# A change to a kernel

A Trainium2 kernel in raw Bass. Each change is traced through the code before it is run; then its result is given, and at the end why.

## The inputs

From the reference program:

~~~python
D_MODEL = 1024
BATCH = 1
SEQ = 128
DEPTH = 2
DEC_BATCH = 1
DEC_SEQ = 256
PAST_LEN = 128
GRID_W = 64
N_MIXERS = 2
N_HY = (DEPTH + 1) // 2
N_RG = DEPTH // 2
HY_ORDER = 2
HY_SHORT = 3
FILTER_BANDS = 16
FILTER_EMB = 1 + 2 * FILTER_BANDS
FILTER_HIDDEN = 64
FILTER_EPS = 1e-6
MIN_DECAY = math.log(1e-2) / 0.3
MAX_DECAY = math.log(1e-2) / 1.5
D_RNN = D_MODEL
RG_BLOCK = 256
RG_NBLOCKS = D_RNN // RG_BLOCK
RG_CONV = 4
RG_C = 8.0
N_EXPERTS = 16
N_GROUPS = 4
EXPERTS_PER_GROUP = N_EXPERTS // N_GROUPS
TOP_K = 2
D_EXPERT = 1024
MOE_BLOCK = 128
NORM_EPS = 1e-6
kernel_name = 'hybrid_hyena_rglru_moe_diffusion_step'
~~~

The reference program's inputs, by name, type and shape:

~~~text
x_prompt: float32 [1, 128, 1024]
x_sample: float32 [1, 256, 1024]
state_rglru: float32 [1, 1, 2, 1024]
c: float32 [1, 1024]
c_ctx: float32 [1024]
ada_w: float32 [2, 1024, 6144]
ada_b: float32 [2, 6144]
norm_mix: float32 [2, 1024]
norm_moe: float32 [2, 1024]
norm_final: float32 [1024]
hy_w_in: float32 [1, 1024, 3072]
hy_b_in: float32 [1, 3072]
hy_conv_w: float32 [1, 3, 3072]
hy_conv_b: float32 [1, 3072]
hy_f_w1: float32 [1, 33, 64]
hy_f_b1: float32 [1, 64]
hy_f_freq: float32 [1, 64]
hy_f_w2: float32 [1, 64, 64]
hy_f_b2: float32 [1, 64]
hy_f_w3: float32 [1, 64, 4096]
hy_f_skip: float32 [1, 2, 1024]
hy_w_out: float32 [1, 1024, 1024]
hy_b_out: float32 [1, 1024]
rg_w_in: float32 [1, 1024, 2048]
rg_b_in: float32 [1, 2048]
rg_conv_w: float32 [1, 4, 1024]
rg_conv_b: float32 [1, 1024]
rg_wa: float32 [1, 2, 4, 256, 256]
rg_ba: float32 [1, 2, 1024]
rg_wx: float32 [1, 2, 4, 256, 256]
rg_bx: float32 [1, 2, 1024]
rg_lambda: float32 [1, 2, 1024]
rg_w_out: float32 [1, 1024, 1024]
rg_b_out: float32 [1, 1024]
router_w: float32 [1024, 16]
router_bias: float32 [16]
moe_w1: float32 [2, 16, 1024, 1024]
moe_w3: float32 [2, 16, 1024, 1024]
moe_w2: float32 [2, 16, 1024, 1024]
~~~

## The kernel

This version passes the check below. Parts that the changes do not touch are left out, as marked.

~~~python
from contextlib import ExitStack
import collections
import math
import numpy as np
import concourse.bass as bass
from concourse import mybir
F32 = mybir.dt.float32
I32 = mybir.dt.int32
ALU = mybir.AluOpType
ACT = mybir.ActivationFunctionType
AX = mybir.AxisListType.X
P = 128
D = 1024
KD = D // P
CTX, LAT, GRID = 128, 256, 64
N = CTX + LAT
NT = N // P
TILES = ((0,), (1, 2))
HALF = 512
LAYERS, NE, NG = 2, 16, 4
SLOTS = 10
UNROLL = 2
WORDS = 4096
# ... lines 24 to 26 left out
BASE = 64
EXTRA = 32
NX = (N - BASE) // EXTRA
# ... lines 30 to 39 left out
BA, BX, ST, NMIX, NMOE = 0, 16, 32, 48, 64
# ... lines 41 to 51 left out
def constants():
# ... lines 53 to 65 left out
    for name, n in (("lat", LAT), ("ctx", CTX)):
        k = np.arange(n) if n == CTX else np.concatenate([np.arange(0, n, 2), np.arange(n - 1, 0, -2)])
        sign = (-1.0) ** k
        at = np.pi * (2 * k[None, :] + 1) * (2 * np.arange(n)[:, None] + 1) / (4 * n)
        plus, minus = np.cos(at) + sign * np.sin(at), np.cos(at) - sign * np.sin(at)
        half = n // 2
        both = np.stack([plus[:half], minus[:half]])
# ... lines 73 to 76 left out
        at = np.pi * (2 * k[None, :] + 1) * filter_times(n)[:, None] / (2 * n)
# ... lines 78 to 94 left out
    def __init__(self, engine, sem, base=0):
        self.engine, self.sem, self.base, self.n = engine, sem, base, 0
# ... lines 97 to 99 left out
        self.engine.wait_ge(self.sem, self.base + self.n)
PER = dict(sq=8, ss_mm=1, rms=1, rinv=1, rb_mm=1, nrm=8, hT_act=BY_ACT, hT_dve=KD - BY_ACT, ada_mm=12, o_mm=8, x_upd=8,
           rt_mm=3, rt_ev=1, rt_exp=1, rt_max=1, rt_mask=1, tok_mm=6, tok=6, route=1, pick=18, gpick=16,
           xT_mm=16, xT=16, w1_mm=16, w13_mm=16, sig=16, hid=16, gpT_mm=8, gpT=8, hidT_mm=16, hidT=16, w2_mm=16, yo=16,
# ... lines 104 to 119 stand in the diff
ADA = LAYERS * 24
X_AT, A_AT, FIRST_AT = (0, 1), (2, 3, 14), (2, 3, 14, 7, 8, 9, 0, 1)
K_AT, W_AT = 4 * PIECE, 10 * PIECE
ACC_AT = 15 * PIECE
# ... lines 124 to 133 left out
def plan():
    used, where = collections.Counter(), {}
    def take(key, slot, n=1):
        where[key] = (slot, used[slot] + 1)
        used[slot] += n
    for kind, n in stream():
        at = FIRST_AT[n] if kind == "ada" and n < 8 else A_AT[(n - 8) % 3] if kind == "ada" else \
# ... lines 141 to 150 left out
        for slot in range(SLOTS):
# ... lines 152 to 170 left out
    for u, (engine, key) in enumerate(order):
# ... lines 172 to 175 left out
def program(nc, A, y_prompt, y_sample, new_state):
    where, (pool, pool_order, pool_count) = plan(), pool_plan()
    with ExitStack() as ctx:
# ... lines 179 to 181 left out
        def S(name):
            if name not in sems:
                sems[name] = ctx.enter_context(nc.semaphore(name))
            return sems[name]
        halves = sb("halves", [P, SLOTS * WORDS])
        ring = halves[:, 0:SLOTS * WORDS].rearrange("p (s w) -> p s w", s=SLOTS)
# ... lines 188 to 192 left out
        RG = sb("RG", [P, HALF])[:, :]
# ... lines 194 to 200 left out
        VT = sb("VT", [P, 4, P])
# ... lines 202 to 204 left out
        small = sb("small", [P, 100])
        PS = ctx.enter_context(nc.psum_tensor("PS", [P, 8, HALF], F32))
        passes = small[0:1, 96:97]
# ... lines 208 to 249 left out
        counts_i = misc[0:1, 860:860 + 2 * NE].bitcast(I32)
        def cut(region, at, n):
            return region[:, at:at + n]
        pick = stack[:, 0, :].rearrange("p (t r) -> p t r", t=NT)
        gpick = cut(hT, 192, NT * P).rearrange("p (t r) -> p t r", t=NT)
        xT = cut(hT, 576, 2 * HALF).rearrange("p (i c m) -> p i c m", i=2, m=P)
        gpT = cut(hT, 1600, N)
        hid = cut(hT, 1984, HALF)
        hidT = cut(hT, 2496, HALF).rearrange("p (c m) -> p c m", m=P)
        yo = (cut(misc, 0, HALF), RG)
# ... lines 260 to 263 left out
        Xpick = cut(misc, 1088, NT * EXTRA).rearrange("p (t r) -> p t r", t=NT)
        Xgpick = cut(misc, 1184, NT * P).rearrange("p (t r) -> p t r", t=NT)
        Xxg = cut(misc, 1568, 256)
        XxT = cut(misc, 1824, 256).rearrange("p (c m) -> p c m", m=P)
        XgpT = cut(misc, 2080, N)
        Xhid = cut(misc, 2464, 256)
        XhidT = cut(pre[:, :, :].rearrange("p a n -> p (a n)"), 0, 256).rearrange("p (c m) -> p c m", m=P)
        Xyo = cut(misc, 2720, 256)
# ... lines 272 to 281 left out
        def _(sp):
            def load(key, src, dst, *released):
                for sem, value in released:
                    sp.wait_ge(S(sem), value)
                sp.dma_start(dst, src).then_inc(S(f"w_ready{where[key][0]}"), 16)
            def k8(slot):
                return ring[:, slot, :].rearrange("p (k n) -> p k n", k=8)
            def k4(slot):
                return ring[:, slot, :].rearrange("p (k n) -> p k n", k=4)
            sp.dma_start(hT[0:64, 640:1216], A["filter_in"]).then_inc(S("f_in"), 16)
            ada = [A["ada_w"][l].rearrange("(k p) n -> p k n", p=P) for l in range(LAYERS)]
            w_in = [A[name][0].rearrange("(k p) n -> p k n", p=P) for name in ("hy_w_in", "rg_w_in")]
            w_out = [A[name][0].rearrange("(k p) n -> p k n", p=P) for name in ("hy_w_out", "rg_w_out")]
            def columns(src, q):
                return src[:, :, q * HALF:(q + 1) * HALF]
# ... lines 297 to 299 left out
            sp.dma_start(xc[:, :, :], A["x"]).then_inc(S("x_in"), 16)
            def k_piece(key, k):
                at = int(where[key][0][5:]) * PIECE
                return halves[:, at:at + PIECE].rearrange("p (k n) -> p k n", k=k)
            for kind, n in stream():
                key = (kind, n)
                if kind == "ada":
                    if n >= 8:
                        sp.wait_ge(S("ada_mm"), n - 7 if n < 11 else n - 2)
                    k, g = n % 8, n % 24 // 8
                    sp.dma_start(k_piece(key, 1), ada[n // 24][:, k:k + 1, PIECE * g:PIECE * g + PIECE]) \
                        .then_inc(S(where[key][0]), 16)
                elif kind == "in":
                    if n < 2:
                        sp.wait_ge(S("ada_mm"), 7 + n)
                    else:
                        sp.wait_ge(S("in_mm0"), 2 * n - 2)
                    sp.dma_start(k_piece(key, 8), w_in[0][:, :, 256 * n:256 * n + 256]).then_inc(S(where[key][0]), 16)
                else:
                    if n < 3:
                        sp.wait_ge(S("ada_mm"), ADA)
# ... lines 321 to 334 stand in the diff
                def expert(c, e):
                    name, half = order[c]
                    n = w[name].shape[2] // 2
                    return w[name][:, l * NE:(l + 1) * NE][:, bass.ds(e, 1), n * half:n * half + n, :]
                def load_expert(c, r, e, *released):
# ... lines 340 to 349 stand in the diff
                        load_expert(c, r, e, ("w1_mm", before("w1_mm", l) + e - 1), ("x_w1_mm", X_BEGUN + passes))
# ... lines 351 to 358 stand in the diff
                    load_expert(3, 0, 0, ("pl_mm", pool["y", 2, 3][0] + 1))
                    load_expert(4, 0, 0, ("pl_mm", pool["y", 3, 3][0] + 1))
                    load_expert(5, 0, 0, ("z_done", UNITS))
                    load_expert(0, 1, 1, ("Y", NT * UNITS))
                    load_expert(0, 0, 0, ("o_mm", 8))
                    load_expert(1, 0, 0, ("o_mm", 8))
# ... lines 365 to 371 stand in the diff
                    load_expert(0, 0, 0, ("rg_done", 6))
                    load_expert(2, 0, 0, ("in_mm1", 12))
                    load_expert(3, 0, 0, ("in_mm1", 16))
                    load_expert(0, 1, 1, ("rg_done", 8))
                    load_expert(4, 0, 0, ("o_mm", 16))
                    load_expert(5, 0, 0, ("o_mm", 16))
# ... lines 378 to 392 stand in the diff
            a = nc.scalar
            act.dma_start(VT[:, :, :], A["vectors"]).then_inc(S("v_in"), 16)
            act.dma_start(cst[:, 0:NEARLY], A["cst"][:, 0:NEARLY]).then_inc(S("ones_in"), 16)
            act.dma_start(window, A["window"]).then_inc(S("win_in"), 16)
# ... lines 397 to 401 left out
            a.activation(pre[:, 0, 0:16], cond, ACT.Sigmoid).then_inc(S("c_sig"), 1)
            def emptied(key, dst):
                u = pool[key][0]
                act.wait_ge(S("pl_mm"), u + 1)
                a.activation(dst, PS[:, 3 + u % 5, 0:dst.shape[1]], ACT.Copy).then_inc(S("pl_act"), 1)
# ... lines 407 to 425 left out
            a.activation(stack[64:P, 1, :], stack[64:P, 0, :], ACT.Copy, scale=-1.0).then_inc(S("f_stack"), 1)
# ... lines 427 to 439 left out
            def table(function):
                a.activation(small[:, 99:100], eps, function).then_inc(S("table"), 1)
            def norm(tag, sem, value):
                if tag:
                    table(ACT.Sqrt)
# ... lines 445 to 450 stand in the diff
                        e = group * UNROLL + r
                        extra = act.value_load(counts_i[0:1, bass.ds(e, 1)], min_val=0, max_val=NX)
# ... lines 453 to 484 stand in the diff
                        emptied(("K", i, ft, r), spec[i][r][:, ft, :])
            def filter_abs(i):
                act.wait_ge(S("pl_dve"), pool["rows", i, NT - 1, 1][2])
                if i:
# ... lines 489 to 491 left out
            def ada_rows(g):
# ... lines 493 to 495 left out
                a.activation(RG, PS[:, 2, :], ACT.Copy).then_inc(S("rows_ev"), 1)
# ... lines 497 to 618 left out
            for l in range(LAYERS):
# ... lines 620 to 625 left out
                def token_tile(i):
                    act.wait_ge(S("tok_mm"), before("tok_mm", l) + i + 1)
                    a.activation(h[:, i // 2, i % 2 * HALF:i % 2 * HALF + HALF].rearrange("p (k c) -> p k c", k=4),
                                 PS[:, 2 + i, :].rearrange("p (c k) -> p k c", k=4), ACT.Copy).then_inc(S("tok"), 1)
                table(ACT.Exp)
                act.wait_ge(S("rt_mm"), before("rt_mm", l) + 1)
                a.activation(pre[:, 0, :], PS[:, 0, 0:N], ACT.Copy).then_inc(S("rt_ev"), 1)
# ... lines 633 to 645 left out
            for i in range(6):
                act.wait_ge(S("y_mm"), i + 1)
                half, t = Y_ORDER[i]
# ... lines 649 to 661 left out
        def _(pe):
            def mm(out, lhsT, rhs, start, stop):
                return nc.tensor.matmul(out, lhsT, rhs, start=start, stop=stop)
            def tr(out, in_):
                n = in_.shape[0]
                return nc.tensor.transpose(out, in_, ident[0:n, 0:n])
            def ready(key, more=0):
                slot, use = where[key]
                pe.wait_ge(S(f"w_ready{slot}"), 16 * use + more)
            def piece(key):
                sem, use = where[key]
                pe.wait_ge(S(sem), 16 * use)
                at = int(sem[5:]) * PIECE
# ... lines 675 to 703 left out
            def spectrum(i):
                lat = lags[:, 2 * CTX:].rearrange("p (k r f) -> p k r f", k=2, r=2)
                pe.wait_ge(S("pl_dve"), pool["rows", i, NT - 1, 1][2])
                for r, src in enumerate((fa, fb)):
                    bank = take(("K", i, 0, r))
                    mm(PS[:, bank, :], lags[:, CTX * r:CTX * r + CTX], src[:, 0, :], True, True).then_inc(S("pl_mm"), 1)
                for r, src in enumerate((fa, fb)):
                    for k in (1, 0):
                        bank = take(("K", i, 1 + k, r))
                        mm(PS[:, bank, :], lat[:, k, r, :], src[:, 1 + k, :], True, True).then_inc(S("pl_mm"), 1)
# ... lines 714 to 755 left out
            mm(PS[0:64, 1, 0:N], f_w1, features, True, True).then_inc(S("f_mm"), 1)
# ... lines 757 to 797 left out
            def mixer0():
                pe.wait_ge(S("f_sin"), 1)
                mm(PS[:, 1, 0:N], f_w2, f_h1, True, True).then_inc(S("f_mm"), 1)
# ... lines 801 to 850 left out
            def mixer1():
# ... lines 852 to 902 left out
                tr(PS[0:16, 0, 0:P], state_cols).then_inc(S("st_mm"), 1)
# ... lines 904 to 908 left out
            def token_tile(l, i):
                t, half = i // 2, i % 2
# ... lines 911 to 936 left out
            def chunk(rows, c):
                return rows[:, 2 * P * (c // 2):2 * P * (c // 2) + 2 * P].rearrange("p (c j) -> p j c", j=2)[:, c % 2, :]
            def gather(l, bank, groups, picked, width):
                m = P // groups
                for t in range(NT):
                    for g in range(groups):
                        last = mm(PS[m * g:m * g + m, bank, 0:width], picked[:, t, :],
                                  h[:, t, width * g:width * g + width], t == 0, t == NT - 1)
                return last
            def tokens_of_two(i):
                for c in range(4):
                    at = HALF * i + P * c
                    for t in range(NT):
                        last = mm(PS[:, TOKEN_BANKS[i], P * c:P * c + P], h[:, t, at:at + P], pick[:, t, :],
                                  t == 0, t == NT - 1)
                last.then_inc(S("xT_mm"), 1)
            def weight(r, c):
                return ring[:, moe_slot(r, c), :].rearrange("p (k n) -> p k n", k=4)
            def expert_layer(l):
                def arrived(c, r, group):
                    slot = moe_slot(r, c)
                    use = where["moe", l, slot][1]
                    if c < 4:
# ... lines 960 to 1002 stand in the diff
                    tokens_of_two(i)
                pe.wait_ge(S("route"), before("route", l) + 1)
                m = BASE
                def combine(k, bank):
                    g, c = k // 4, k % 4
                    mm(PS[:, bank, 0:N], yo[g][:, P * c:P * c + P], gpT, True, True).then_inc(S("c_mm"), 1)
                def passed(passes_done, bank):
                    at = [b for k, b in X_COMBINE].index(bank)
                    pe.wait_ge(S("x_acc"), X_ADDED - 8 + 8 * passes_done + at + 1)
                def spread(l, pair, passes_done, lo, hi):
                    for i in range(lo, hi):
                        bank = SPREAD_BANKS[i]
                        if i == 0:
                            pe.wait_ge(S("acc_done"), added(l, pair))
                        if bank in SPREAD_BANKS[:i]:
                            pe.wait_ge(S("acc_done"), added(l, pair, SPREAD_BANKS.index(bank) + 1))
                        else:
                            passed(passes_done, bank)
                        combine(COMBINE[i][0], bank)
                with pe.Fori(0, NE // UNROLL) as group:
                    for r in range(UNROLL):
                        e = group * UNROLL + r
# ... lines 1025 to 1030 stand in the diff
                                if k % 4 == 0:
                                    if b == 2 and r == 0:
                                        pe.wait_ge(S("xT"), before("xT", l) + 2 * group + half + 1)
                                    arrived(c, r, group)
                                for g in range(2):
                                    last = mm(PS[m * g:m * g + m, b, :], xT[:, half, k % 4, m * r:m * r + m],
# ... lines 1037 to 1090 stand in the diff
                    combine(k, bank)
            for l in range(LAYERS):
                if l == 0:
                    mixer0()
# ... lines 1095 to 1100 left out
            for i, (half, t) in enumerate(Y_ORDER):
                pe.wait_ge(S("acc_done"), added(LAYERS, 0) + 4 + 4 * half)
                bank = 2 + 2 * t + half
                for c in range(4):
                    last = tr(PS[:, bank, P * c:P * c + P], xc[:, 4 * half + c, P * t:P * t + P])
                last.then_inc(S("y_mm"), 1)
        @block.vector
        def _(dve):
# ... lines 1109 to 1117 left out
                            pre[:, 0, 0:16].rearrange("p (s k) -> p k s", s=2), ALU.mult).then_inc(S("c_ready"), 1)
            link(v.memset(passes, 0.0))
            v.memset(small[0:1, 93:94], 0.0).then_inc(S("acc_done"), ADDED)
            v.memset(small[0:1, 94:95], 0.0).then_inc(S("c_mm"), SPREAD)
# ... lines 1122 to 1127 stand in the diff
                dve.wait_ge(S("pl_mm"), u + 1)
                return 3 + u % 5
            def mod_columns(n):
                l, g = n // 3, n % 3
# ... lines 1132 to 1138 left out
            def norm_scale(tag):
                l = tag // 2
                sc_, at = ((SC1, NMIX), (SC2, NMOE))[tag % 2]
                weight = VT[:, 2, at + 8 * l:at + 8 * l + 8].unsqueeze(2).broadcast_to([P, KD, 2])
                v.scalar_tensor_tensor(MODA[:, tag, :, :], MOD[:, l, 8 * sc_:8 * sc_ + 8, :], 1.0, weight,
# ... lines 1144 to 1167 left out
            def norm_apply(tag):
                if tag % 2 == 0 and tag:
                    dve.wait_ge(S("acc_done"), ADDED + before("acc_done", tag // 2))
                dve.wait_ge(S("rb_mm"), tag + 1)
                for k in range(KD):
                    v.tensor_tensor(hT3[:, k, :], xc[:, k, :], PS[:, 1, 0:N], ALU.mult).then_inc(S("nrm"), 1)
# ... lines 1174 to 1375 left out
            def recurrence(j):
# ... lines 1377 to 1387 left out
                for c in range(2):
                    col = ST + 8 * d + 2 * n + c
                    for s, lo, hi in ((0, 0, CTX), (1, CTX, N)):
                        at = (lambda ap: ap[:, lo:hi]) if d == 0 else (lambda ap: ap[:, lo:hi][:, ::-1])
# ... lines 1392 to 1413 left out
            def mixer1():
# ... lines 1415 to 1435 left out
                v.memset(small[0:1, 94:95], 0.0).then_inc(S("rec_out"), 1)
# ... lines 1437 to 1516 left out
            def count_extras(l):
# ... lines 1518 to 1529 left out
                if l == 0:
                    v.memset(small[0:1, 97:98], 0.0).then_inc(S("x_acc"), X_ADDED)
                v.memset(small[0:1, 95:96], 0.0).then_inc(S("route"), 1)
                dve.wait_ge(S("route"), before("route", l) + 1)
            def expert_layer(l):
# ... lines 1535 to 1553 left out
                def add_output(l, pair, tiles, passes_done=None):
                    dve.wait_ge(S("acc_done"), added(l, pair))
                    if passes_done is not None:
                        dve.wait_ge(S("x_acc"), X_ADDED + 8 * passes_done)
                    for i, (k, bank) in enumerate(tiles):
                        dve.wait_ge(S("c_mm"), before("c_mm", l) + 8 * pair + i + 1)
                        add_expert(l, k, bank).then_inc(S("acc_done"), 1)
# ... lines 1561 to 1567 stand in the diff
                    dve.wait_ge(S("x_sig"), n + 1)
                    xch.link(v.tensor_tensor(Xhid, Xhid, PS[:, 4, 0:256], ALU.mult))
                    dve.wait_ge(S("x_w13_mm"), X_BEGUN + n + 1)
                    v.tensor_tensor(Xhid, Xhid, PS[:, 5, 0:256], ALU.mult).then_inc(S("x_hid"), 1)
                    dve.wait_ge(S("x_pick"), n + e + (NE * l + 1))
# ... lines 1573 to 1586 stand in the diff
                for r, column in enumerate((cols[:, 0:3], pcols)):
                    one_hot(pick[:, :, BASE * r:BASE * r + BASE], base_iota, column, None, BASE, "pick")
                count_extras(l)
                with dve.Fori(0, NE // UNROLL) as group:
                    for r in range(UNROLL):
                        e = group * UNROLL + r
                        ch = Chain(dve, S("moe_chain"), DVE_BASE_LINKS * (e + NE * l))
                        extra = dve.value_load(counts_i[0:1, bass.ds(e, 1)], min_val=0, max_val=NX)
                        done = dve.value_load(counts_i[0:1, NE:][0:1, bass.ds(e, 1)], min_val=0, max_val=2 * LAYERS * NX)
# ... lines 1596 to 1602 left out
                        dve.wait_ge(S("xT_mm"), before("xT_mm", l) + 2 * group + 2)
                        one_hot(pick[:, :, BASE * r:BASE * r + BASE], base_iota, pcols, None, BASE, "pick")
                        dve.wait_ge(S("sig"), before("sig", l) + e + 1)
                        ch.link(v.tensor_tensor(hid, hid, PS[:, 2, :], ALU.mult))
                        one_hot(gpick[:, :, BASE * r:BASE * r + BASE], base_iota, cols[:, 0:3], cols[:, 3:6], BASE,
# ... lines 1608 to 1628 stand in the diff
                else:
                    norm(2 * l)
                    mixer1()
                residual(l)
# ... lines 1633 to 1643 left out
                v.scalar_tensor_tensor(h[:, t, :], PS[:, 2 + 2 * t:4 + 2 * t, :].rearrange("p b n -> p (b n)"),
                                       rstd[:, t:t + 1], nf, ALU.mult, ALU.mult).then_inc(S("y_out"), 1)
Z_ORDER = ((0, 0), (0, 1), (1, 0), (2, 0), (1, 1), (2, 1))
COMBINE = ((0, 2), (4, 3), (1, 4), (5, 5), (2, 7), (6, 0), (3, 6), (7, 1))
# ... lines 1648 to 1654 stand in the diff
def laid_out(inputs, features):
    vectors = np.zeros((4, P, P), np.float32)
    def put(block, at, a):
        rows = np.asarray(a, np.float32).reshape(-1, P)
        vectors[block, at:at + rows.shape[0]] = rows
    for block, at, name in ((0, HB, "hy_b_in"), (0, HW, "hy_conv_w"), (0, HCB, "hy_conv_b"), (1, SKIP, "hy_f_skip"),
# ... lines 1661 to 1664 left out
        put(block, at, inputs[name])
# ... lines 1666 to 1674 left out
    filter_in[:, N + 64:N + 192] = np.tile(np.asarray(inputs["hy_f_w2"])[0], (1, 2))
    return np.ascontiguousarray(vectors.transpose(2, 0, 1)), \
        np.ascontiguousarray(x.T.reshape(KD, P, N).transpose(1, 0, 2)), router, filter_in
def kernel(**inputs):
# ... lines 1679 to 1684 left out
    A = {name: nc.dram_tensor(f"in_{name}", a.shape, F32, kind="ExternalInput").ap() for name, a in arrays.items()}
# ... lines 1686 to 1689 left out
~~~

## The check

Each version is built for the chip and then run in the instruction-level simulator with its race detector on. The run must end, and the outputs must be finite and agree with the reference within bounds. A version can fail by a data race, a semaphore race, a deadlock, NaN or inf, wrong values, a read of memory that it has not written, or a refusal by the build. The simulator fills memory that was never written with NaN and refuses most reads of bytes that still belong to an earlier tile.

## Change 1, to the kernel above

~~~diff
--- before.py
+++ after.py
@@ -104,16 +104,19 @@
            c_mm=64, acc_done=64)
 def before(name, index):
     return PER[name] * index
-MOE_RELEASE = ("w13_last", "w13_last", "w13_last", "w13_last", "w2_first", "w2_mm")
+MOE_RELEASE = ("w1_mm", "w1_mm", "w13_mm", "w13_mm", "w2_first", "w2_mm")
+X_RELEASE = ("x_w1_mm", "x_w1_mm", "x_w13_mm", "x_w13_mm", "x_w2_mm", "x_w2_mm")
 def moe_slot(r, c):
     return c + 6 * r if c < 4 else c
 def last_tiles(l):
     return sorted(COMBINE) if l == LAYERS - 1 else COMBINE
 def added(l, pair, tiles=0):
     return ADDED - 8 + before("acc_done", l) + 8 * pair + tiles
-def freed(l, slot):
-    c = slot % 6
-    return MOE_RELEASE[c], NE * l + (NE - 1 if slot < 4 else NE)
+def last_user(slot):
+    return NE - 2 if slot < 4 else NE - 1
+def freed(l, slot, passes):
+    c, e = slot % 6, last_user(slot)
+    return (MOE_RELEASE[c], NE * l + e + 1), (X_RELEASE[c], X_BEGUN + passes[e])
 ADDED, SPREAD, GATED, X_ADDED, X_BEGUN = 16, 8, 1, 9, 1
 DVE_BASE_LINKS, DVE_EXTRA_LINKS = 3, 2
 PIECE = 2048
@@ -321,14 +324,19 @@
                     else:
                         sp.wait_ge(S("in_mm0"), 22)
                     sp.dma_start(k_piece(key, 2), w_out[0][:, 2 * n:2 * n + 2, :]).then_inc(S(where[key][0]), 16)
+            def passes_to(e):
+                extra = sp.value_load(counts_i[0:1, bass.ds(e, 1)], min_val=0, max_val=NX)
+                done = sp.value_load(counts_i[0:1, NE:][0:1, bass.ds(e, 1)], min_val=0, max_val=2 * LAYERS * NX)
+                return extra + done
             for l in range(LAYERS):
                 if l:
+                    passes = {e: passes_to(e) for e in (NE - 2, NE - 1)}
                     for q in (2, 3, 0, 1):
                         slot = where["in", l, q][0]
-                        load(("in", l, q), columns(w_in[1], q), k8(slot), freed(l - 1, slot))
+                        load(("in", l, q), columns(w_in[1], q), k8(slot), *freed(l - 1, slot, passes))
                     for q, name in enumerate(("rg_wa", "rg_wx")):
                         load((name[3:], l), A[name][0].rearrange("d n (k p) c -> p (d n k) c", p=P),
-                             ring[:, 4 + q, :].rearrange("p (a c) -> p a c", a=16), freed(l - 1, 4 + q))
+                             ring[:, 4 + q, :].rearrange("p (a c) -> p a c", a=16), *freed(l - 1, 4 + q, passes))
                 w = {m: A[m].rearrange("l e (k p j) n -> p (l e) k (j n)", p=P, j=j)
                      for m, j in (("moe_w1", 4), ("moe_w3", 4), ("moe_w2", 2))}
                 order = (("moe_w1", 0), ("moe_w1", 1), ("moe_w3", 0), ("moe_w3", 1), ("moe_w2", 0), ("moe_w2", 1))
@@ -340,10 +348,6 @@
                     slot = moe_slot(r, c)
                     load(("moe", l, slot), expert(c, e), ring[:, slot, :].rearrange("p (o k n) -> p o k n", o=1, k=1 if c < 4 else 2),
                          *released)
-                def passes_to(e):
-                    extra = sp.value_load(counts_i[0:1, bass.ds(e, 1)], min_val=0, max_val=NX)
-                    done = sp.value_load(counts_i[0:1, NE:][0:1, bass.ds(e, 1)], min_val=0, max_val=2 * LAYERS * NX)
-                    return extra + done
                 def load_first_two(r, e):
                     passes = passes_to(e - 2)
                     for c in range(2):
@@ -351,8 +355,9 @@
                     for c in range(2, 4):
                         load_expert(c, r, e, ("w13_mm", before("w13_mm", l) + e - 1), ("x_w13_mm", X_BEGUN + passes))
                 def load_last(r, e):
+                    passes = passes_to(e - 1)
                     for c in range(4, 6):
-                        load_expert(c, r, e, (MOE_RELEASE[c], NE * l + e))
+                        load_expert(c, r, e, (MOE_RELEASE[c], NE * l + e), (X_RELEASE[c], X_BEGUN + passes))
                 if l == 0:
                     load_expert(3, 1, 1)
                     load_expert(2, 0, 0, ("pl_mm", pool["y", 1, 3][0] + 1))
@@ -365,7 +370,7 @@
                     load_expert(1, 1, 1, ("o_mm", 8))
                     load_expert(2, 1, 1, ("o_mm", 8))
                 else:
-                    load_expert(3, 1, 1, freed(l - 1, moe_slot(1, 3)))
+                    load_expert(3, 1, 1, *freed(l - 1, moe_slot(1, 3), passes))
                     load_expert(1, 0, 0, ("in_mm1", 8))
                     for q in range(2):
                         load(("out", l, q), w_out[l][:, 4 * q:4 * q + 4, :], k4(4 + q), ("rg_mm", 32))
@@ -378,15 +383,15 @@
                     load_expert(1, 1, 1, ("o_mm", 16))
                     load_expert(2, 1, 1, ("o_mm", 16))
                 sp.wait_ge(S("route"), before("route", l) + 1)
+                load_first_two(0, 2)
                 load_last(1, 1)
-                load_first_two(0, 2)
                 with sp.Fori(1, NE // UNROLL - 1) as group:
                     for r in range(UNROLL):
                         e = group * UNROLL + r
+                        load_first_two(1 - r, e + 1)
                         load_last(r, e)
-                        load_first_two(1 - r, e + 1)
+                load_first_two(1, NE - 1)
                 load_last(0, NE - 2)
-                load_first_two(1, NE - 1)
                 load_last(1, NE - 1)
         @block.scalar
         def _(act):
@@ -445,6 +450,16 @@
                 squares(tag, NORM_ORDER[tag], sem, value)
                 norm_root(tag)
                 modulate(tag)
+            def pass_tokens(n):
+                act.wait_ge(S("x_gpT_mm"), n + 1)
+                a.activation(XgpT, PS[:, 7, 0:N], ACT.Copy).then_inc(S("x_gpT"), 1)
+                act.wait_ge(S("x_xT_mm"), n + 1)
+                a.activation(XxT, PS[:, 1, 0:256].rearrange("p (c m) -> p c m", m=P), ACT.Copy).then_inc(S("x_xT"), 1)
+            def pass_units(n):
+                act.wait_ge(S("x_w1_mm"), X_BEGUN + n + 1)
+                a.activation(Xhid, PS[:, 4, 0:256], ACT.Sigmoid).then_inc(S("x_sig"), 1)
+                act.wait_ge(S("x_hT_mm"), n + 1)
+                a.activation(XhidT, PS[:, 7, 0:256].rearrange("p (c m) -> p c m", m=P), ACT.Copy).then_inc(S("x_hT"), 1)
             def expert_layer(l):
                 with act.Fori(0, NE // UNROLL) as group:
                     for r in range(UNROLL):
@@ -453,32 +468,36 @@
                         done = act.value_load(counts_i[0:1, NE:][0:1, bass.ds(e, 1)], min_val=0, max_val=2 * LAYERS * NX)
                         act.wait_ge(S("w1_mm"), before("w1_mm", l) + e + 1)
                         a.activation(hid, PS[:, 2, :], ACT.Sigmoid).then_inc(S("sig"), 1)
-                        with act.If(extra > 0):
-                            with act.Fori(0, extra) as j:
-                                n = done + j
-                                act.wait_ge(S("x_gpT_mm"), n + 1)
-                                a.activation(XgpT, PS[:, 7, 0:N], ACT.Copy).then_inc(S("x_gpT"), 1)
-                                act.wait_ge(S("x_xT_mm"), n + 1)
-                                a.activation(XxT, PS[:, 1, 0:256].rearrange("p (c m) -> p c m", m=P), ACT.Copy) \
-                                    .then_inc(S("x_xT"), 1)
-                                act.wait_ge(S("x_w1_mm"), X_BEGUN + n + 1)
-                                a.activation(Xhid, PS[:, 4, 0:256], ACT.Sigmoid).then_inc(S("x_sig"), 1)
-                                act.wait_ge(S("x_hT_mm"), n + 1)
-                                a.activation(XhidT, PS[:, 0, 0:256].rearrange("p (c m) -> p c m", m=P), ACT.Copy) \
-                                    .then_inc(S("x_hT"), 1)
-                        act.wait_ge(S("hidT_mm"), before("hidT_mm", l) + e + 1)
-                        a.activation(hidT, PS[:, 2, :].rearrange("p (c m) -> p c m", m=P), ACT.Copy) \
-                            .then_inc(S("hidT"), 1)
-                        if r:
+                        def units_turned():
+                            act.wait_ge(S("hidT_mm"), before("hidT_mm", l) + e + 1)
+                            a.activation(hidT, PS[:, 2, :].rearrange("p (c m) -> p c m", m=P), ACT.Copy) \
+                                .then_inc(S("hidT"), 1)
+                        def next_tokens():
                             with act.If(group < NE // UNROLL - 1):
                                 for i, bank in enumerate(TOKEN_BANKS):
                                     act.wait_ge(S("xT_mm"), before("xT_mm", l) + 2 * group + i + 3)
                                     a.activation(xT[:, i, :, :], PS[:, bank, :].rearrange("p (c m) -> p c m", m=P), ACT.Copy) \
                                         .then_inc(S("xT"), 1)
-                        if r:
+                        def gates_turned():
                             act.wait_ge(S("gpT_mm"), before("gpT_mm", l) + group + 1)
                             act.wait_ge(S("c_mm"), SPREAD + before("c_mm", l) + 8 * group)
                             a.activation(gpT, PS[:, 3, 0:N], ACT.Copy).then_inc(S("gpT"), 1)
+                        with act.If(extra > 0):
+                            pass_tokens(done)
+                            units_turned()
+                            pass_units(done)
+                            if r:
+                                next_tokens()
+                                gates_turned()
+                            with act.If(extra > 1):
+                                with act.Fori(1, extra) as j:
+                                    pass_tokens(done + j)
+                                    pass_units(done + j)
+                        with act.If(extra < 1):
+                            units_turned()
+                            if r:
+                                next_tokens()
+                                gates_turned()
             def spectrum(i):
                 for ft in (0, 2):
                     for r in range(2):
@@ -960,43 +979,48 @@
                         pe.wait_ge(S(f"w_ready{slot}"), 16 * use + group * 16)
                     else:
                         pe.wait_ge(S(f"w_ready{slot}"), 16 * (use + r) + group * 32)
-                def extra_pass(r, group, e, n):
-                    m, width = EXTRA, 256
+                XM, WIDTH = EXTRA, 256
+                def pass_gather(r, group, e, n):
                     pe.wait_ge(S("x_pick"), n + e + (NE * l + 1))
-                    pe.wait_ge(S("acc_done"), added(l, group, 8 * r))
+                    pe.wait_ge(S("acc_done"), added(l, group, 8))
                     pe.wait_ge(S("x_acc"), X_ADDED + 8 * n)
-                    gather(l, 0, 4, Xpick, width).then_inc(S("x_G_mm"), 1)
+                    gather(l, 0, 4, Xpick, WIDTH).then_inc(S("x_G_mm"), 1)
                     for t in range(NT):
                         last = tr(PS[:, 7, P * t:P * t + P], Xgpick[:, t, :])
                     last.then_inc(S("x_gpT_mm"), 1)
+                def pass_tokens(n):
                     pe.wait_ge(S("x_xg"), n + 1)
                     for c in range(2):
                         last = tr(PS[:, 1, P * c:P * c + P], Xxg[:, P * c:P * c + P])
                     last.then_inc(S("x_xT_mm"), 1)
+                def pass_first_two(r, n):
                     pe.wait_ge(S("x_xT"), n + 1)
                     for b, at, done_sem in ((4, 0, "x_w1_mm"), (5, 2, "x_w13_mm")):
                         for k in range(KD):
                             for g in range(4):
-                                last = mm(PS[m * g:m * g + m, b, 0:width], XxT[:, k % 2, m * (k // 2):m * (k // 2) + m],
-                                          weight(r, at + k // 4)[:, k % 4, width * g:width * g + width], k == 0, k == KD - 1)
+                                last = mm(PS[XM * g:XM * g + XM, b, 0:WIDTH],
+                                          XxT[:, k % 2, XM * (k // 2):XM * (k // 2) + XM],
+                                          weight(r, at + k // 4)[:, k % 4, WIDTH * g:WIDTH * g + WIDTH], k == 0, k == KD - 1)
                         last.then_inc(S(done_sem), 1)
+                def pass_units(n):
                     pe.wait_ge(S("x_hid"), n + 1)
+                    pe.wait_ge(S("x_gpT"), n + 1)
                     for c in range(2):
-                        last = tr(PS[:, 0, P * c:P * c + P], chunk(Xhid, c))
+                        last = tr(PS[:, 7, P * c:P * c + P], chunk(Xhid, c))
                     last.then_inc(S("x_hT_mm"), 1)
+                def pass_last(r, n):
                     pe.wait_ge(S("x_hT"), n + 1)
                     for k in range(KD):
-                        arrived(4 + k // 4, r, group)
                         for g in range(4):
-                            last = mm(PS[m * g:m * g + m, 6, 0:width], XhidT[:, k % 2, m * (k // 2):m * (k // 2) + m],
-                                      weight(r, 4 + k // 4)[:, k % 4, width * g:width * g + width], k == 0, k == KD - 1)
+                            last = mm(PS[XM * g:XM * g + XM, 1, 0:WIDTH],
+                                      XhidT[:, k % 2, XM * (k // 2):XM * (k // 2) + XM],
+                                      weight(r, 4 + k // 4)[:, k % 4, WIDTH * g:WIDTH * g + WIDTH], k == 0, k == KD - 1)
                     last.then_inc(S("x_w2_mm"), 1)
+                def pass_combine(n):
                     pe.wait_ge(S("x_yo"), n + 1)
-                    pe.wait_ge(S("x_gpT"), n + 1)
-                    pe.wait_ge(S("hid"), before("hid", l) + e + 1)
                     for k, bank in X_COMBINE:
                         g, kk = k // 2, k % 2
-                        mm(PS[:, bank, 0:N], Xyo[m * g:m * g + m, P * kk:P * kk + P], XgpT[m * g:m * g + m, :],
+                        mm(PS[:, bank, 0:N], Xyo[XM * g:XM * g + XM, P * kk:P * kk + P], XgpT[XM * g:XM * g + XM, :],
                            True, True).then_inc(S("x_c_mm"), 1)
                 pe.wait_ge(S("pick"), before("pick", l) + UNROLL)
                 for i in range(2):
@@ -1025,6 +1049,7 @@
                         extra = pe.value_load(counts_i[0:1, bass.ds(e, 1)], min_val=0, max_val=NX)
                         done = pe.value_load(counts_i[0:1, NE:][0:1, bass.ds(e, 1)], min_val=0, max_val=2 * LAYERS * NX)
                         for b, at, done_sem in ((2, 0, "w1_mm"), (3, 2, "w13_mm")):
+                            passed(done, b)
                             for k in range(KD):
                                 half = k // 4
                                 c = at + half
@@ -1037,54 +1062,87 @@
                                               weight(r, c)[:, k % 4, HALF * g:HALF * g + HALF], k == 0, k == KD - 1)
                             last.then_inc(S(done_sem), 1)
                         pe.wait_ge(S("yo"), GATED + before("yo", l) + e)
-                        with pe.If(extra > 0):
-                            with pe.Fori(0, extra) as j:
-                                extra_pass(r, group, e, done + j)
-                        if r:
-                            with pe.If(group < NE // UNROLL - 1):
-                                pe.wait_ge(S("pick"), before("pick", l) + e + 3)
-                                passed(done + extra, TOKEN_BANKS[0])
-                                tokens_of_two(0)
-                        else:
-                            with pe.If(group > 0):
-                                spread(l, group, done + extra, 0, 4)
-                        pe.wait_ge(S("hid"), before("hid", l) + e + 1)
-                        passed(done + extra, 2)
-                        for c in range(4):
-                            last = tr(PS[:, 2, P * c:P * c + P], chunk(hid, c))
-                            if c == 0:
-                                last.then_inc(S("w13_last"), 1)
-                        last.then_inc(S("hidT_mm"), 1)
-                        if r:
-                            with pe.If(group < NE // UNROLL - 1):
-                                passed(done + extra, TOKEN_BANKS[1])
-                                tokens_of_two(1)
+                        def units_turned():
+                            pe.wait_ge(S("hid"), before("hid", l) + e + 1)
+                            for c in range(4):
+                                last = tr(PS[:, 2, P * c:P * c + P], chunk(hid, c))
+                            last.then_inc(S("hidT_mm"), 1)
+                        def gates_turned():
                             pe.wait_ge(S("gpick"), before("gpick", l) + e + 1)
-                            passed(done + extra, 3)
                             for t in range(NT):
                                 last = tr(PS[:, 3, P * t:P * t + P], gpick[:, t, :])
                             last.then_inc(S("gpT_mm"), 1)
-                        else:
-                            with pe.If(group > 0):
-                                spread(l, group, done + extra, 4, KD)
-                        passed(done + extra, 6)
-                        pe.wait_ge(S("acc_done"), added(l, group, SPREAD_BANKS.index(6) + 1))
-                        pe.wait_ge(S("hidT"), before("hidT", l) + e + 1)
-                        for k in range(KD):
-                            half = k // 4
-                            if k % 4 == 0:
-                                arrived(4 + half, r, group)
-                            for g in range(2):
-                                last = mm(PS[m * g:m * g + m, 6, :], hidT[:, k % 4, m * half:m * half + m],
-                                          weight(r, 4 + half)[:, k % 4, HALF * g:HALF * g + HALF], k == 0, k == KD - 1)
-                            if k == 3:
-                                last.then_inc(S(MOE_RELEASE[4]), 1)
-                        last.then_inc(S("w2_mm"), 1)
-                        if r:
-                            pe.wait_ge(S("gpT"), before("gpT", l) + group + 1)
-                        else:
-                            passed(done + extra, 3)
-                            pe.wait_ge(S("acc_done"), added(l, group, 8))
+                        def second_matrix():
+                            passed(done, 6)
+                            pe.wait_ge(S("acc_done"), added(l, group, SPREAD_BANKS.index(6) + 1))
+                            pe.wait_ge(S("hidT"), before("hidT", l) + e + 1)
+                            for k in range(KD):
+                                half = k // 4
+                                if k % 4 == 0:
+                                    arrived(4 + half, r, group)
+                                for g in range(2):
+                                    last = mm(PS[m * g:m * g + m, 6, :], hidT[:, k % 4, m * half:m * half + m],
+                                              weight(r, 4 + half)[:, k % 4, HALF * g:HALF * g + HALF], k == 0, k == KD - 1)
+                                if k == 3:
+                                    last.then_inc(S(MOE_RELEASE[4]), 1)
+                            last.then_inc(S("w2_mm"), 1)
+                        with pe.If(extra > 0):
+                            if not r:
+                                with pe.If(group > 0):
+                                    spread(l, group, done, 0, 4)
+                                    pe.wait_ge(S("hid"), before("hid", l) + e + 1)
+                                    spread(l, group, done, 4, KD)
+                            pass_gather(r, group, e, done)
+                            units_turned()
+                            pass_tokens(done)
+                            pass_first_two(r, done)
+                            second_matrix()
+                            pass_units(done)
+                            if r:
+                                with pe.If(group < NE // UNROLL - 1):
+                                    pe.wait_ge(S("pick"), before("pick", l) + e + 3)
+                                    tokens_of_two(0)
+                                    tokens_of_two(1)
+                            pass_last(r, done)
+                            if r:
+                                gates_turned()
+                                pe.wait_ge(S("gpT"), before("gpT", l) + group + 1)
+                            pe.wait_ge(S("yo"), GATED + before("yo", l) + e + 1)
+                            pass_combine(done)
+                            with pe.If(extra > 1):
+                                with pe.Fori(1, extra) as j:
+                                    pass_gather(r, group, e, done + j)
+                                    pass_tokens(done + j)
+                                    pass_first_two(r, done + j)
+                                    pass_units(done + j)
+                                    pass_last(r, done + j)
+                                    pass_combine(done + j)
+                        with pe.If(extra < 1):
+                            if r:
+                                with pe.If(group < NE // UNROLL - 1):
+                                    pe.wait_ge(S("pick"), before("pick", l) + e + 3)
+                                    passed(done, TOKEN_BANKS[0])
+                                    tokens_of_two(0)
+                            else:
+                                with pe.If(group > 0):
+                                    spread(l, group, done, 0, 4)
+                            units_turned()
+                            if r:
+                                with pe.If(group < NE // UNROLL - 1):
+                                    passed(done, TOKEN_BANKS[1])
+                                    tokens_of_two(1)
+                                gates_turned()
+                            else:
+                                with pe.If(group > 0):
+                                    spread(l, group, done, 4, KD)
+                            second_matrix()
+                            if r:
+                                pe.wait_ge(S("gpT"), before("gpT", l) + group + 1)
+                            else:
+                                pe.wait_ge(S("acc_done"), added(l, group, 8))
+                extra = pe.value_load(counts_i[0:1, NE - 1:NE], min_val=0, max_val=NX)
+                done = pe.value_load(counts_i[0:1, 2 * NE - 1:2 * NE], min_val=0, max_val=2 * LAYERS * NX)
+                pe.wait_ge(S("x_acc"), X_ADDED + 8 * (done + extra))
                 pe.wait_ge(S("yo"), GATED + before("yo", l + 1))
                 pe.wait_ge(S("acc_done"), added(l, NE // UNROLL))
                 for k, bank in last_tiles(l):
@@ -1122,6 +1180,7 @@
             v.memset(small[0:1, 95:96], 0.0).then_inc(S("yo"), GATED)
             v.memset(small[0:1, 97:98], 0.0).then_inc(S("x_w1_mm"), X_BEGUN)
             v.memset(small[0:1, 98:99], 0.0).then_inc(S("x_w13_mm"), X_BEGUN)
+            v.memset(small[0:1, 92:93], 0.0).then_inc(S("x_w2_mm"), X_BEGUN)
             link(v.memset(eps, EPS))
             def source(key):
                 u = pool[key][0]
@@ -1561,7 +1620,7 @@
                 def extra_picks():
                     one_hot(Xpick, extra_iota, xcols[:, 0:3], None, EXTRA, "x_pickA")
                     one_hot(Xgpick, extra_iota, xcols[:, 0:3], xcols[:, 3:6], EXTRA, "x_pick")
-                def extra_pass(group, r, e, n):
+                def pass_units(e, n):
                     xch = Chain(dve, S("x_chain"), DVE_EXTRA_LINKS * n)
                     dve.wait_ge(S("x_G_mm"), n + 1)
                     v.tensor_copy(Xxg, PS[:, 0, 0:256]).then_inc(S("x_xg"), 1)
@@ -1573,14 +1632,15 @@
                     dve.wait_ge(S("x_gpT_mm"), n + 1)
                     xch.link(v.tensor_scalar(xcols[:, 0:3], xcols[:, 0:3], -float(EXTRA), None, ALU.add))
                     extra_picks()
-                    dve.wait_ge(S("x_w2_mm"), n + 1)
-                    v.tensor_copy(Xyo, PS[:, 6, 0:256]).then_inc(S("x_yo"), 1)
-                    dve.wait_ge(S("acc_done"), added(l, group, 8 * r))
+                    assert xch.n == DVE_EXTRA_LINKS
+                def pass_added(group, n):
+                    dve.wait_ge(S("x_w2_mm"), X_BEGUN + n + 1)
+                    v.tensor_copy(Xyo, PS[:, 1, 0:256]).then_inc(S("x_yo"), 1)
+                    dve.wait_ge(S("acc_done"), added(l, group, 8))
                     dve.wait_ge(S("x_acc"), X_ADDED + 8 * n)
                     for i, (k, bank) in enumerate(X_COMBINE):
                         dve.wait_ge(S("x_c_mm"), 8 * n + i + 1)
                         add_expert(l, k, bank).then_inc(S("x_acc"), 1)
-                    assert xch.n == DVE_EXTRA_LINKS
                 take(cols[:, 0:3], rankm, 0)
                 take(cols[:, 3:6], gates, 0)
                 link(take(pcols, rankm, 1))
@@ -1608,21 +1668,28 @@
                                 "gpick")
                         dve.wait_ge(S("w13_mm"), before("w13_mm", l) + e + 1)
                         v.tensor_tensor(hid, hid, PS[:, 3, :], ALU.mult).then_inc(S("hid"), 1)
-                        with dve.If(extra > 0):
-                            with dve.Fori(0, extra) as j:
-                                extra_pass(group, r, e, done + j)
                         if not r:
                             with dve.If(group > 0):
-                                add_output(l, group, [(k, bank) for (k, _), bank in zip(COMBINE, SPREAD_BANKS)], done + extra)
-                        dve.wait_ge(S("x_pick"), done + extra + e + (NE * l + 1))
+                                add_output(l, group, [(k, bank) for (k, _), bank in zip(COMBINE, SPREAD_BANKS)], done)
+                        with dve.If(extra > 0):
+                            pass_units(e, done)
                         dve.wait_ge(S("gpick"), before("gpick", l) + e + 1)
                         dve.wait_ge(S("w2_mm"), before("w2_mm", l) + e + 1)
                         dve.wait_ge(S("c_mm"), SPREAD + before("c_mm", l) + 8 * group)
                         for g in range(2):
                             last = v.tensor_copy(yo[g][BASE * r:BASE * r + BASE, :], PS[BASE * g:BASE * g + BASE, 6, :])
                         last.then_inc(S("yo"), 1)
+                        with dve.If(extra > 0):
+                            pass_added(group, done)
+                            with dve.If(extra > 1):
+                                with dve.Fori(1, extra) as j:
+                                    pass_units(e, done + j)
+                                    pass_added(group, done + j)
+                        dve.wait_ge(S("x_pick"), done + extra + e + (NE * l + 1))
                         assert ch.n == DVE_BASE_LINKS, ch.n
-                add_output(l, NE // UNROLL, last_tiles(l))
+                extra = dve.value_load(counts_i[0:1, NE - 1:NE], min_val=0, max_val=NX)
+                done = dve.value_load(counts_i[0:1, 2 * NE - 1:2 * NE], min_val=0, max_val=2 * LAYERS * NX)
+                add_output(l, NE // UNROLL, last_tiles(l), done + extra)
             for l in range(LAYERS):
                 if l == 0:
                     mixer0()
@@ -1648,7 +1715,7 @@
 Y_ORDER = ((0, 0), (0, 1), (0, 2), (1, 0), (1, 1), (1, 2))
 SPREAD_BANKS = (6, 4, 5, 7, 1, 0, 3, 4)
 TOKEN_BANKS = (0, 5)
-X_COMBINE = ((0, 6), (2, 4), (4, 0), (6, 5), (1, 7), (3, 1), (5, 2), (7, 3))
+X_COMBINE = ((0, 2), (2, 6), (4, 4), (6, 7), (1, 1), (3, 0), (5, 5), (7, 3))
 _INS = ["ada_w", "norm_final", "hy_w_in", "hy_f_w3", "hy_w_out", "rg_w_in", "rg_wa", "rg_wx", "rg_w_out", "moe_w1",
         "moe_w3", "moe_w2"]
 _OUTS = [(1, CTX, D), (1, LAT, D), (1, 1, 2, D)]
~~~

### Trace

1. The hunks, in order.
 - Tables: `MOE_RELEASE` uses `w1_mm`/`w13_mm` in place of `w13_last`. `X_RELEASE`, `last_user` and a two-wait `freed` are new.
 - SP: `passes_to` moves up, layer 1 builds `passes`, `load_last` gains an extra-pass wait, and `load_first_two` goes ahead of `load_last`.
 - ACT: the extra pass is split into `pass_tokens` and `pass_units`, interleaved with the base expert. The XhidT source moves from bank 0 to 7.
 - PE: the pass is split into six parts. Bank 7 takes the hidden transpose and bank 1 the second product. `passed(done, b)` precedes w1 and w13, and a wait on `x_acc` follows the loop.
 - DVE: `x_w2_mm` starts at 1 through `small[0:1, 92:93]`. The pass becomes `pass_units`/`pass_added`, the spread add precedes it, and the x_pick wait moves to the end.
 - `X_COMBINE` gets a new bank order.

2. Names. Does `passes` in SP clash with the tile `passes = small[0:1, 96:97]`? The assignment under `if l:` makes it local to the SP function. Its uses stand under `if l:` or the `else` of `if l == 0`, and `load_first_two` and `load_last` bind their own. It is always bound before use.

3. Release counts. `last_user` gives expert 14 for slots 0-3 and 15 for 4-9. Slots 6-9 belong to r=1, and 4 and 5 are shared. `slot % 6` maps 6,7,8,9 to c=0..3. `freed(0, 4, passes)` is w2_first >= 16 and x_w2_mm >= 1 + all passes. `freed(0, 0, passes)` is w1_mm >= 15 and x_w1_mm >= 1 + passes through expert 14. All uses are covered.

4. Does the new SP order deadlock?
 - First trip: `load_first_two(0, 2)` needs w1_mm >= 1 and expert 0's passes. Those use the w2 slots loaded before the loop. Then `load_last(1, 1)` needs w2_mm >= 1 and x_w2_mm >= 1 + passes through expert 0.
 - Middle, e=2: `load_first_two(1, 3)` needs expert 1's passes, whose w2 came with `load_last(1, 1)`. Then `load_last(0, 2)`.
 - Last: e=13 issues first_two(0,14) and last(1,13). Then come first_two(1,15), last(0,14), last(1,15).
 Each load waits only on experts whose six pieces were already issued.

5. The new layer-1 `value_load`s read `counts_i`. Can `count_extras(1)` overwrite first? SP reads before issuing `("in", 1, q)`, and layer-1 routing needs those weights, so that write follows. Other writers of `misc[860:892]` between the layers, if any, are in lines left out.

6. `x_w2_mm` starts at 1 by the DVE memset. PE increments once per pass, DVE waits `X_BEGUN + n + 1`, and SP waits 1 + passes. The counts agree. Whether column 92 of `small` holds anything else is left out; it is inside the 100 columns.

7. An expert with extra > 0, r=0, group g >= 1. `spread` takes banks 6,4,5,7, then waits `hid`, then 1,0,3,4. Bank 3 held w13, which DVE reads for hid, so the wait covers it. The second use of bank 4 waits added(l,g,2), the add of index 1. DVE runs hid, then `add_output`, then `pass_units`, matching PE. `pass_gather` waits acc_done >= 16+64l+8g, the total after the eight adds. For g=0, l=0 that is 16 = ADDED.

8. The three engines in the first pass.
 - PE: gather and x_gpT_mm, hidT_mm, x_xT_mm, x_w1_mm, x_w13_mm, w2_mm, x_hT_mm, tokens, x_w2_mm, gates, combine.
 - ACT: x_gpT, x_xT, hidT, x_sig, x_hT, xT, gpT.
 - DVE: x_xg, x_hid, next picks, yo, x_yo, adds.
 PE's x_xT_mm needs x_xg, which DVE gives right after x_G_mm. `second_matrix` needs hidT, which ACT gives before x_sig. `pass_last` needs x_hT, which ACT gives before the tokens. DVE's yo needs only w2_mm and c_mm from PE. No cycle appears.

9. Banks in that pass.
 - Bank 7: gate transposes, read for XgpT. `pe.wait_ge(S("x_gpT"), n + 1)` precedes the hidden transposes.
 - Bank 1: token transposes, read for XxT. x_xT is waited before first_two, so `pass_last` may write.
 - Banks 0 and 5 with r=1: x_xg and x_hid are waited before `tokens_of_two`.
 - Bank 3: hid is waited before gates_turned.
 The PSUM page of the Trainium skill makes any two engines in one bank and quadrant a collision, so the readers' completion waits matter; each is printed.

10. `pass_combine`, bank by bank. 2: hidT waited in `second_matrix`. 6: yo e+1. 4 and 5: x_hid, which follows x_sig and both DVE reads. 7: x_hT. 1: x_yo. 0: x_xg, and with r=1 the tokens. Is the ACT read of tokens in 0 and 5 finished? ACT runs `next_tokens` before `gates_turned`, and PE waits gpT. The Trainium skill's PSUM page calls ScalarE's queue strict FIFO, so gpT's completion increment comes after those reads. 3: gpT for r=1; for r=0 hid, and with group > 0 the acc_done wait in `pass_gather`, which covers the spread's add.

11. Second pass, j=1. `pass_gather` waits x_acc >= 9+8n, so all eight banks are drained. XgpT, Xhid, XhidT, XxT and Xyo are rewritten only after a PE semaphore of pass n+1, behind pass n's matmuls; the tensor page states that matmuls complete in program order.

12. Does moving `gates_turned` after `second_matrix` expose gpick? Formerly w2_mm implied that PE had read gpick, and DVE rewrites it next group. Now w2_mm comes first. With extra > 0, DVE also runs `pass_added`, whose `x_c_mm` waits follow the gate transposes in PE order. With extra < 1 the gates still precede `second_matrix`. That closes it.

13. Next expert. `passed(done, 2)` and `passed(done, 3)` wait x_acc at positions 0 and 7. With done=1 the latter is 1+8+8=17 = 9+8, the full count, so after w13 every bank is drained. This replaces the removed `passed(done + extra, ...)` waits. Bank 2 at w1 needs also hidT, waited earlier; bank 3 needs gpT at r=1, or the spread's add: acc_done added 8 is waited in both branches.

14. `Xpick`/`Xgpick`: pick count at expert e is done+e+16l+1, and the pass rewrites after x_G_mm and x_gpT_mm. `extra_picks` runs once per pass, so the end wait done+extra+e+16l+1 is met. `DVE_EXTRA_LINKS` is 2: the Xhid link and the xcols link, with the assert after both.

15. Accumulation. In X_COMBINE the k values 0..7 each appear once and the banks are distinct. `pass_added` waits acc_done 8 and x_acc 8n before touching xc, and the spread waits x_acc for `done`. The layer-end adds wait done+extra of expert 15; PE waits the same before `last_tiles`. Final acc_done is 72+64l = added(l, 8). Values agree.

16. The forecast is a pass. The riskiest new access is `pass_combine` writing banks 0 and 5 after tokens, closed by `pe.wait_ge(S("gpT"), before("gpT", l) + group + 1)`. What remains open is unseen use of `misc` between layers and of `small` column 92.

Verdict before the run: it passes the check (chance of passing: 80 in 100).

### Result

The version passed the check. It also gave the right result on a Trainium2 chip.

## Why change 1 passed

A near version failed with a data race:

~~~text
PsumBankConflict: PSUM bank conflict (core 0): DVE READ(PS) and the earlier PE WRITE(PS) both use PSUM bank 3, partitions 0-31, and nothing orders them: the earlier instruction is PE instruction #1166 and engine DVE is only synchronized with PE instructions through #1159.
Prior Instruction I-3452 :  PE Matmult wait:S[x_acc]>=R[PE_tmp_3396] out=[dt.float32@PS_set+1536:[[4096, 128], [1, 384]]] in=[dt.float32@hT_set+1600:[[3072, 128], [1, 384]], dt.float32@misc_set+384:[[3072, 128], [1, 128]]] start_tensor_calc=True stop_tensor_calc=True tile_size=(128, 128) tile_position=(0, 0)  update:S[c_mm]++1
[cut]
~~~

From that version to this one:

~~~diff
--- before.py
+++ after.py
@@ -1090,5 +1090,7 @@
                             if not r:
                                 with pe.If(group > 0):
-                                    spread(l, group, done, 0, KD)
+                                    spread(l, group, done, 0, 4)
+                                    pe.wait_ge(S("hid"), before("hid", l) + e + 1)
+                                    spread(l, group, done, 4, KD)
                             pass_gather(r, group, e, done)
                             units_turned()
~~~

The easiest place to break is PSUM bank 3 in an r=0 expert with an extra pass and `group > 0`. In that bank w13 writes its product, DVE reads it in `v.tensor_tensor(hid, hid, PS[:, 3, :], ALU.mult).then_inc(S("hid"), 1)`, and the spread then writes a combine into it, since `SPREAD_BANKS = (6, 4, 5, 7, 1, 0, 3, 4)` has 3 at index 6. Nothing else in the spread waits for that DVE read before bank 3 is written: directly ahead of that write it waits only `x_acc`, through `passed(passes_done, bank)`, which counts earlier passes' adds. The line `pe.wait_ge(S("hid"), before("hid", l) + e + 1)`, placed before `spread(l, group, done, 4, KD)`, orders it.

The near version ran `spread(l, group, done, 0, KD)` with no such wait. Its message fits: the PE Matmult at `PS_set+1536` (3 × 512, bank 3) waits on `x_acc` and increments `c_mm`, as `combine` does, and a DVE read of bank 3 is unordered with it. The DVE instruction is cut from the message, but the repair only splits the spread and adds a wait on `hid`, which the `hid` multiply increments, and with it the version passes. The rule, one bank and quadrant never used by two engines unordered, comes from the PSUM page of the Trainium skill and from the message. With extra < 1, `units_turned()` between the two spread calls supplies the same wait.

The trace in hindsight. The forecast was right. Step 7 decided it: it names bank 3, the DVE read for `hid` and the wait that covers it. Step 10 repeats the point for the combine.

Step 9 is true in "hid is waited before gates_turned", but it does not list the r=0 spread, which also writes bank 3 and which step 7 had covered. Step 13 holds as well: for r=0 the wait on acc_done added 8 stands inside `pass_gather` in the extra > 0 branch and at the end of the extra < 1 branch. Step 15 is false in "Final acc_done is 72+64l": that is the count the layer-end adds wait for, and those eight adds bring it to 80+64l.

Steps 5 and 6 rested on left-out lines, for `misc` and column 92; the passing run settles both in the simulator.

To carry over. When a PE sequence is split into branches that reorder its waits, check in each branch, for every PSUM bank's next writer, that the last reader on another engine is waited for; a wait on a different reader's semaphore whose counted increments come before that last read, such as `x_acc` here, does not cover it.
